# A change to a kernel

A Trainium2 kernel in Tile. Each change is traced through the code before it is run; then its result is given, and at the end why.

## The inputs

From the reference program:

~~~python
D_MODEL = 1024
BATCH = 1
SEQ = 256
DEPTH = 2
DEC_BATCH = 1
DEC_SEQ = 32
PAST_LEN = 256
CHUNK = 64
N_META = 16
WINDOW = 128
WINDOW_CHUNKS = WINDOW // CHUNK
SWA_CACHE = min(WINDOW, PAST_LEN)
ATTN_HEADS = 8
ATTN_KV_HEADS = 2
HEAD_DIM = 64
GROUP = ATTN_HEADS // ATTN_KV_HEADS
ATTN_SCALE = HEAD_DIM ** -0.5
RET_HEADS = 8
RET_DK = 64
RET_DV = 64
ATTN_WIDTH = ATTN_HEADS * HEAD_DIM
KV_WIDTH = ATTN_KV_HEADS * HEAD_DIM
RET_QK_WIDTH = RET_HEADS * RET_DK
RET_V_WIDTH = RET_HEADS * RET_DV
MIX_WIDTH = ATTN_WIDTH + RET_V_WIDTH
IN_WIDTH = ATTN_WIDTH + 2 * KV_WIDTH + 2 * RET_QK_WIDTH + 2 * RET_V_WIDTH
SPLIT_POINTS = (ATTN_WIDTH,
                ATTN_WIDTH + KV_WIDTH,
                ATTN_WIDTH + 2 * KV_WIDTH,
                ATTN_WIDTH + 2 * KV_WIDTH + RET_QK_WIDTH,
                ATTN_WIDTH + 2 * KV_WIDTH + 2 * RET_QK_WIDTH,
                ATTN_WIDTH + 2 * KV_WIDTH + 2 * RET_QK_WIDTH + RET_V_WIDTH)
D_FF = 2816
ROPE_BASE = 10000.0
def setup_inputs(seed: int = 0) -> dict:
    key = jax.random.key(seed)
    ks = jax.random.split(key, 20)
    def nrm(k, shape, scale):
        return scale * jax.random.normal(k, shape, jnp.float32)
    def gain(k, shape):
        return 1.0 + 0.1 * jax.random.normal(k, shape, jnp.float32)
    return {
        'x_prompt': nrm(ks[0], (BATCH, SEQ, D_MODEL), 1.0),
        'x_sample': nrm(ks[1], (DEC_BATCH, DEC_SEQ, D_MODEL), 1.0),
        'cache_swa_k': nrm(ks[2], (DEPTH, DEC_BATCH, SWA_CACHE, ATTN_KV_HEADS, HEAD_DIM), 1.0),
        'cache_swa_v': nrm(ks[3], (DEPTH, DEC_BATCH, SWA_CACHE, ATTN_KV_HEADS, HEAD_DIM), 1.0),
        'state_ret': nrm(ks[4], (DEPTH, DEC_BATCH, RET_HEADS, RET_DK, RET_DV), 1.0),
        'meta_tokens': nrm(ks[5], (N_META, D_MODEL), 1.0),
        'w_in': nrm(ks[6], (DEPTH, D_MODEL, IN_WIDTH), D_MODEL ** -0.5),
        'w_out': nrm(ks[7], (DEPTH, MIX_WIDTH, D_MODEL), MIX_WIDTH ** -0.5),
        'attn_sinks': nrm(ks[8], (DEPTH, ATTN_HEADS), 0.5),
        'ffn1_w_in': nrm(ks[9], (DEPTH, D_MODEL, 2 * D_FF), D_MODEL ** -0.5),
        'ffn1_w_out': nrm(ks[10], (DEPTH, D_FF, D_MODEL), D_FF ** -0.5),
        'ffn2_w_in': nrm(ks[11], (DEPTH, D_MODEL, 2 * D_FF), D_MODEL ** -0.5),
        'ffn2_w_out': nrm(ks[12], (DEPTH, D_FF, D_MODEL), D_FF ** -0.5),
        'norm_ffn1_pre': gain(ks[13], (DEPTH, D_MODEL)),
        'norm_ffn1_post': gain(ks[14], (DEPTH, D_MODEL)),
        'norm_mix_pre': gain(ks[15], (DEPTH, D_MODEL)),
        'norm_mix_post': gain(ks[16], (DEPTH, D_MODEL)),
        'norm_ffn2_pre': gain(ks[17], (DEPTH, D_MODEL)),
        'norm_ffn2_post': gain(ks[18], (DEPTH, D_MODEL)),
        'final_norm': gain(ks[19], (D_MODEL,)),
    }
def setup_inputs(seed=0):
    import zlib
    import numpy as np
    out = dict(_drawn_inputs(seed))
    spreads = {}
    factors = {'attn_sinks': 8.0}
    for name, (base, spread) in spreads.items():
        noise = np.random.default_rng([zlib.crc32(name.encode()), seed]).standard_normal(out[name].shape)
        drawn = base * np.exp(spread * noise) if base else spread * noise
        out[name] = __import__('jax').numpy.asarray(drawn.astype(out[name].dtype))
    for name, factor in factors.items():
        out[name] = (out[name] * factor).astype(out[name].dtype)
    return out
~~~

## The kernel

This version passes the check below. Parts that the changes do not touch are left out, as marked.

~~~python
from contextlib import ExitStack
import numpy as np
import concourse.bass as bass
import concourse.tile as tile
from concourse import mybir
from concourse._compat import with_exitstack
F32 = mybir.dt.float32
F32R = mybir.dt.float32r
ACTF = mybir.ActivationFunctionType
ALU = mybir.AluOpType
AXX = mybir.AxisListType.X
P = 128
DM = 1024
KD = DM // P
DEPTH = 2
NMETA = 16
SEQ = 256
DEC = 32
CH = 64
N = NMETA + SEQ + DEC
SA = NMETA + SEQ
DFF = 2816
KF = DFF // P
INW = 2816
H = 8
HD = 64
TEND = SEQ + CH
EPS = 1e-6
TT = ((0, 128), (128, 128), (256, 48))
C_RK, C_RQ, C_RV, C_Q, C_K, C_G = 1280, 768, 1792, 0, 512, 2304
WIN = {1: (0, 80), 2: (0, 144), 3: (16, 208), 4: (80, 272)}
VP = {"E": (0, 80), "F": (80, 144), "G": (16, 144), "I": (144, 272), "S": (272, 304)}
PIECES = {1: (("E", 80),), 2: (("E", 80), ("F", 64)), 3: (("G", 128), ("I", 64)), 4: (("F", 64), ("I", 128))}
BUFS = 10
AHEAD = 8
RAWS = 4
def shape_tables():
    pos = np.concatenate([np.arange(CH - NMETA, TEND), np.arange(DEC)]).astype(np.float64)
    f = 10000.0 ** (-np.arange(HD // 2, dtype=np.float64) / (HD // 2))
    fr = np.tile(f, 4)
# ... lines 41 to 49 left out
    same = ((key >= 256) & (key < SA) & (qi < SA)) | ((key >= SA) & (qi >= SA))
# ... lines 51 to 70 left out
def tile_hybrid_step(ctx, tc, I, O):
    nc = tc.nc
    PE, ACT, DVE, POOL, SP = nc.tensor, nc.scalar, nc.vector, nc.gpsimd, nc.sync
    const = ctx.enter_context(tc.tile_pool(name="const", bufs=1))
    wp = ctx.enter_context(tc.tile_pool(name="wp", bufs=1))
    ap = ctx.enter_context(tc.tile_pool(name="ap", bufs=1))
    ps = ctx.enter_context(tc.tile_pool(name="ps", bufs=8, space=bass.MemoryType.PSUM))
    ctx.enter_context(tc.manual_schedule())
    def bank():
        return ps.tile([P, 512], F32, tag="bk", name="bk")
    chunks = []
    def ch_ffn_in(w):
        v = w.rearrange("(k p) (s c) -> p k s c", p=P, s=2)
        for g in range(KF // 2):
            for kk in range(KD // 2):
                chunks.append((v[:, 2 * kk:2 * kk + 2, :, g * 256:(g + 1) * 256], dict(k=2, s=2)))
    def ch_cols(w, c0, nk):
        v = w.rearrange("(k p) c -> p k c", p=P)
        for kk in range(nk // 2):
            chunks.append((v[:, 2 * kk:2 * kk + 2, c0:c0 + 512], dict(k=2)))
    def ch_pair(w, c0):
        v = w.rearrange("(k p) c -> p k c", p=P)
        for kk in range(KD // 4):
            chunks.append((v[:, 4 * kk:4 * kk + 4, c0:c0 + 256], dict(k=4)))
    def ch_qkv(w):
        v = w[:, 0:1024].rearrange("(k p) (s c) -> p k s c", p=P, s=2)
        for kk in range(KD // 2):
            chunks.append((v[:, 2 * kk:2 * kk + 2, :, 0:256], dict(k=2, s=2)))
    for l in range(DEPTH):
        ch_ffn_in(I["ffn1_w_in"][l])
        ch_cols(I["ffn1_w_out"][l], 0, KF)
        ch_cols(I["ffn1_w_out"][l], 512, KF)
        ch_qkv(I["w_in"][l])
        for c0 in (C_Q + 256, C_RK, C_RQ, C_RV, C_RK + 256, C_RQ + 256, C_RV + 256, C_G, C_G + 256):
            ch_pair(I["w_in"][l], c0)
        ch_cols(I["w_out"][l], 0, KD)
        ch_cols(I["w_out"][l], 512, KD)
        ch_ffn_in(I["ffn2_w_in"][l])
        ch_cols(I["ffn2_w_out"][l], 0, KF)
        ch_cols(I["ffn2_w_out"][l], 512, KF)
    raws, split = {}, {}
    st = {"dma": 0, "split": 0, "use": 0, "free": 0, "hold": False, "ramp": 0}
    def load_to(c):
        while st["dma"] < min(c, len(chunks)):
            src, dims = chunks[st["dma"]]
            r = wp.tile([P, 1024], F32, tag="raw", bufs=RAWS, name="raw")
            if "s" in dims:
                v = r.rearrange("p (k s c) -> p k s c", **dims)
                for s in range(2):
                    SP.dma_start(out=v[:, :, s], in_=src[:, :, s])
            else:
                SP.dma_start(out=r.rearrange("p (k c) -> p k c", **dims), in_=src)
            raws[st["dma"]] = r
            st["dma"] += 1
    def split_one():
        i = st["split"]
        load_to(i // 2 + 1)
        r = raws[i // 2][:, (i % 2) * 512:(i % 2) * 512 + 512]
        hi = wp.tile([P, 512], F32R, tag="hi", bufs=BUFS, name="hi")
        lo = wp.tile([P, 512], F32R, tag="lo", bufs=BUFS, name="lo")
        ACT.activation(out=hi, in_=r, func=ACTF.Copy)
        DVE.tensor_tensor(out=lo, in0=r, in1=hi.bitcast(F32), op=ALU.subtract)
        split[i] = (hi, lo)
        if i % 2:
            raws.pop(i // 2)
        st["split"] += 1
        load_to((i + 1) // 2 + RAWS)
    def advance(most=2):
        while most and st["split"] < min(st["free"] + AHEAD, 2 * len(chunks)) and not st["hold"]:
            split_one()
            most -= 1
    def piece():
        i = st["use"]
        st["use"] += 1
        while st["split"] <= i:
            split_one()
        return split.pop(i)
    threads = {"a": [], "r": []}
    clock = [0.0]
    later = []
    A, R = threads["a"], threads["r"]
    popped = {"a": 0.0, "r": 0.0}
    def tick(ns):
        clock[0] += ns
        advance()
        while later and later[0][0] <= clock[0]:
            later.pop(0)[1]()
        for nm, q in threads.items():
            if q and clock[0] - popped[nm] >= q[0][1]:
                fn, gap = q.pop(0)
                popped[nm] = clock[0]
                fn()
    def flush():
        while later:
            later.pop(0)[1]()
        while threads["a"] or threads["r"]:
            for q in threads.values():
                if q:
                    q.pop(0)[0]()
    def mm3(out, w, c, xh, xl, first, last):
        hi, lo = w
        a, b = hi[:, c * P:(c + 1) * P], lo[:, c * P:(c + 1) * P]
        PE.matmul(out=out, lhsT=a, rhs=xh, start=first, stop=False)
        PE.matmul(out=out, lhsT=b, rhs=xh, start=False, stop=False)
        PE.matmul(out=out, lhsT=a, rhs=xl, start=False, stop=last)
    def group4(nk, xh, xl, n, order, done):
        bk = [bank() for _ in range(4)]
        for k in range(nk - 4):
            w = piece()
            for m in range(4):
                mm3(bk[m][:, :n], w, m, xh(k), xl(k), k == 0, False)
            st["free"] += 1
            tick(1550)
        ws = [piece() for _ in range(4)]
        for i, m in enumerate(order):
            for j in range(4):
                k = nk - 4 + j
                mm3(bk[m][:, :n], ws[j], m, xh(k), xl(k), k == 0, k == nk - 1)
            done(m, bk)
            if i == 3:
                st["free"] += 4
            tick(1550)
        return bk
    def group2(xh, xl, n, done):
        bk = [bank() for _ in range(2)]
        for k in range(4):
            if k % 2 == 0:
                w = piece()
            for m in range(2):
                mm3(bk[m][:, :n], w, (k % 2) * 2 + m, xh(k), xl(k), k == 0, False)
            st["free"] += k % 2
            tick(775)
        ws = [piece() for _ in range(2)]
        for m in range(2):
            for k in range(4, 8):
                mm3(bk[m][:, :n], ws[(k - 4) // 2], (k % 2) * 2 + m, xh(k), xl(k), False, k == 7)
                if k == 5:
                    tick(775)
            done(m, bk)
            if m == 1:
                st["free"] += 2
            tick(775)
    def cload(name, shape, eng=ACT):
        t = const.tile(shape, F32, name="c_" + name)
        eng.dma_start(out=t, in_=I[name])
        return t
    xtok = []
    load_to(1)
    ident = cload("ident", [P, P])
    with tc.tile_pool(name="xin", bufs=1, reuse_waits="tile") as xin:
        for t, (t0, tn) in enumerate(TT):
            xt = xin.tile([P, DM], F32, name=f"xt{t}")
            if t == 0:
                ACT.dma_start(out=xt[0:NMETA], in_=I["meta_tokens"])
                ACT.dma_start(out=xt[NMETA:P], in_=I["x_prompt"][0, 0:P - NMETA])
            elif t == 1:
                ACT.dma_start(out=xt, in_=I["x_prompt"][0, P - NMETA:2 * P - NMETA])
            else:
                ACT.dma_start(out=xt[0:NMETA], in_=I["x_prompt"][0, 2 * P - NMETA:SEQ])
                ACT.dma_start(out=xt[NMETA:tn], in_=I["x_sample"][0])
            xtok.append(xt)
        load_to(4)
        gr = xin.tile([P, P], F32, name="gr")
        gnames = ["norm_ffn1_pre", "norm_ffn1_post", "norm_mix_pre", "norm_mix_post", "norm_ffn2_pre", "norm_ffn2_post"]
        for i, nm in enumerate(gnames):
            POOL.dma_start(out=gr[16 * i:16 * i + 16], in_=I[nm].rearrange("l (k p) -> (l k) p", p=P))
        ones = const.tile([P, P], F32, name="ones")
        DVE.memset(ones, 1.0)
        epst = const.tile([P, 1], F32, name="epst")
        DVE.memset(epst, EPS)
        gcol = const.tile([P, 96], F32, name="gcol")
        x = ap.tile([P, KD, N], F32, tag="x", name="x")
# ... lines 243 to 260 left out
    def gain(i, l, k):
        c = 16 * i + 8 * l + k
        return gcol[:, c:c + 1]
    rot = cload("rot", [P, 2, N], POOL)
    kdec = cload("kdec", [P, 4, H], POOL)
    gqt = cload("gq", [P, 4, DEC], POOL)
    fin = cload("fin", [P, 8], POOL)
    blk = cload("blk", [P, P], POOL)
    sinkp = const.tile([P, DEPTH, 4], F32, name="sinkp")
    sinks = const.tile([P, DEPTH, 2], F32, name="sinks")
    sinkm = const.tile([P, 2], F32, name="sinkm")
    sk = I["attn_sinks"]
    def sink_ap(off, dims):
        return bass.AP(tensor=sk.tensor, offset=off, ap=dims)
    for par in range(2):
        POOL.dma_start(out=sinkp[64 * par:64 * par + 64], in_=sink_ap(par, [[0, 64], [8, DEPTH], [2, 4]]))
    for b, h0 in enumerate((0, 2, 1, 3)):
        POOL.dma_start(out=sinks[32 * b:32 * b + 32], in_=sink_ap(h0, [[0, 32], [8, DEPTH], [4, 2]]))
        POOL.dma_start(out=sinkm[16 * b:16 * b + 16], in_=sink_ap(h0, [[0, 16], [4, 2]]))
    nsinkp = const.tile([P, DEPTH, 4], F32, name="nsinkp")
    nsinks = const.tile([P, DEPTH, 2], F32, name="nsinks")
    nsinkm = const.tile([P, 2], F32, name="nsinkm")
    def new_act():
        return [ap.tile([P, 4, N], F32R, tag="act", bufs=4, name="act") for _ in range(4)]
    def act_hi(k, ua, pre):
        ACT.activation(out=ua[k // 4][:, k % 4, T0:], in_=x[:, k, T0:], func=ACTF.Copy, scale=gain(*pre, k))
    def act_lo(k, ua, pre):
        DVE.scalar_tensor_tensor(out=ua[2 + k // 4][:, k % 4, T0:], in0=x[:, k, T0:], scalar=gain(*pre, k),
                                 in1=ua[k // 4][:, k % 4, T0:].bitcast(F32), op0=ALU.mult, op1=ALU.subtract)
    def stat_sq(k, acc):
        sq = ap.tile([P, N], F32, tag="sq", bufs=2, name="sq")
        ACT.activation(out=sq[:, T0:], in_=x[:, k, T0:], func=ACTF.Square)
        if k == 0:
            POOL.tensor_copy(acc[:, T0:], sq[:, T0:])
        else:
            POOL.tensor_tensor(out=acc[:, T0:], in0=acc[:, T0:], in1=sq[:, T0:], op=ALU.add)
    def small(name, tag=None, bufs=1):
        return ap.tile([P, N], F32, tag=tag or name, bufs=bufs, name=name)
    def pre_norm(pre, prev):
        ua = new_act()
        acc = small("acc")
        rb = small("rb")
        for k in range(KD + 1):
            if k < KD:
                if prev:
                    prev.step(k)
                act_hi(k, ua, pre)
            if k:
                act_lo(k - 1, ua, pre)
                stat_sq(k - 1, acc)
        st["hold"] = True
        def stats():
            b = bank()
            PE.matmul(out=b[:, T0:N], lhsT=ones, rhs=acc[:, T0:], start=True, stop=True)
            sd = small("sd")
            if prev is None:
                ACT.activation(out=sd[:, T0:], in_=b[:, T0:N], func=ACTF.Sqrt, scale=1.0 / DM, bias=epst)
            else:
                DVE.scalar_tensor_tensor(out=sd[:, T0:], in0=b[:, T0:N], scalar=1.0 / DM, in1=prev.se[:, T0:], op0=ALU.mult,
                                         op1=ALU.add)
                ACT.activation(out=sd[:, T0:], in_=sd[:, T0:], func=ACTF.Sqrt)
            DVE.reciprocal(out=rb[:, T0:], in_=sd[:, T0:])
            st["hold"] = False
        return (lambda k: ua[k // 4][:, k % 4, T0:]), (lambda k: ua[2 + k // 4][:, k % 4, T0:]), rb, stats
    T0 = 0
    class Post:
        def __init__(self, post):
            self.post = post
            self.yg = ap.tile([P, 4, N], F32, tag="act", bufs=4, name="yg")
            self.acc = small("acc")
            self.b2 = None
            self.last = None
        def done0(self, m, bk):
            y = bk[m][:, :N - T0]
            sq = ap.tile([P, N], F32, tag="sq", bufs=2, name="sq")
            ACT.activation(out=sq[:, T0:], in_=y, func=ACTF.Square)
            DVE.tensor_scalar(out=self.yg[:, m, T0:], in0=y, scalar1=gain(*self.post, m), scalar2=None, op0=ALU.mult)
            if m == 0:
                POOL.tensor_copy(self.acc[:, T0:], sq[:, T0:])
            else:
                POOL.tensor_tensor(out=self.acc[:, T0:], in0=self.acc[:, T0:], in1=sq[:, T0:], op=ALU.add)
        def done1(self, m, bk):
            self.bk = bk
            y = bk[m][:, :N - T0]
            sq = ap.tile([P, N], F32, tag="sq", bufs=2, name="sq")
            ACT.activation(out=sq[:, T0:], in_=y, func=ACTF.Square)
            if m < 3:
                POOL.tensor_tensor(out=self.acc[:, T0:], in0=self.acc[:, T0:], in1=sq[:, T0:], op=ALU.add)
            else:
                self.last = sq
        def finish(self):
            b = bank()
            PE.matmul(out=b[:, T0:N], lhsT=ones, rhs=self.acc[:, T0:], start=True, stop=False)
            PE.matmul(out=b[:, T0:N], lhsT=ones, rhs=self.last[:, T0:], start=False, stop=True)
            s = small("s")
            se = small("se")
            ACT.activation(out=s[:, T0:], in_=b[:, T0:N], func=ACTF.Sqrt, scale=1.0 / DM, bias=epst)
            self.s, self.se = s, se
        def step(self, k):
            DVE.tensor_tensor(out=x[:, k, T0:], in0=x[:, k, T0:], in1=self.s[:, T0:], op=ALU.mult)
            if k < 4:
                DVE.tensor_tensor(out=x[:, k, T0:], in0=x[:, k, T0:], in1=self.yg[:, k, T0:], op=ALU.add)
            else:
                DVE.scalar_tensor_tensor(out=x[:, k, T0:], in0=self.bk[k - 4][:, :N - T0], scalar=gain(*self.post, k),
                                         in1=x[:, k, T0:], op0=ALU.mult, op1=ALU.add)
            if k == KD - 1:
                ACT.activation(out=self.se[:, T0:], in_=self.s[:, T0:], func=ACTF.Square, scale=EPS ** 0.5)
        def unscale(self):
            rs = small("rs")
            DVE.reciprocal(out=rs[:, T0:], in_=self.s[:, T0:])
            for k in range(KD):
                POOL.tensor_tensor(out=x[:, k, T0:], in0=x[:, k, T0:], in1=rs[:, T0:], op=ALU.mult)
    def ffn(pre, post, prev, last=False):
        xh, xl, rb, stats = pre_norm(pre, prev)
        n = N - T0
        with tc.tile_pool(name="ffn", bufs=1, reuse_waits="tile") as fp:
            hh = [fp.tile([P, N], F32R, name=f"hh{j}") for j in range(KF)]
            hl = [fp.tile([P, N], F32R, name=f"hl{j}") for j in range(KF)]
            state = {}
            def pair(g, j, bk):
                a = 2 * g + j
                tg = fp.tile([P, N], F32, tag="tg", bufs=2, name="tg")
                sg = fp.tile([P, N], F32, tag="sg", bufs=2, name="sg")
                tu = fp.tile([P, N], F32, tag="tu", bufs=2, name="tu")
                DVE.tensor_tensor(out=tg[:, T0:], in0=bk[j][:, :n], in1=rb[:, T0:], op=ALU.mult)
                ACT.activation(out=sg[:, T0:], in_=tg[:, T0:], func=ACTF.Silu)
                DVE.tensor_tensor(out=tu[:, T0:], in0=bk[2 + j][:, :n], in1=rb[:, T0:], op=ALU.mult)
                DVE.tensor_tensor(out=tu[:, T0:], in0=tu[:, T0:], in1=sg[:, T0:], op=ALU.mult)
                ACT.activation(out=hh[a][:, T0:], in_=tu[:, T0:], func=ACTF.Copy)
                DVE.tensor_tensor(out=hl[a][:, T0:], in0=tu[:, T0:], in1=hh[a][:, T0:].bitcast(F32), op=ALU.subtract)
            held = []
            def done(g):
                def f(m, bk):
                    if g == 0:
                        if m >= 2:
                            held.append((g, m - 2, bk))
                    elif m >= 2:
                        for h in held:
                            pair(*h)
                        held.clear()
                        pair(g, m - 2, bk)
                return f
            for g in range(KF // 2):
                if g == 1:
                    stats()
                    if prev:
                        prev.unscale()
                group4(KD, xh, xl, n, (0, 2, 1, 3), done(g))
            p = Post(post)
            hx, lx = (lambda k: hh[k][:, T0:]), (lambda k: hl[k][:, T0:])
            group4(KF, hx, lx, n, range(4), p.done0)
            ACT.preload_act_table(ACTF.Sqrt)
            group4(KF, hx, lx, n, range(4), p.done1)
            if not last:
                p.finish()
        return p
    def mixer(l, prev):
        nonlocal T0
        lastl = l == DEPTH - 1
        xh, xl, rb, stats = pre_norm((2, l), prev)
        with tc.tile_pool(name="mix", bufs=1, reuse_waits="tile") as mp:
            def tl(name, shape, dt=F32, tag=None, bufs=1):
                return mp.tile(shape, dt, tag=tag or name, bufs=bufs, name=name)
# ... lines 424 to 434 left out
            qs = tl("qs", [P, 2, 2, 2, DEC])
            POOL.memset(qr, 0.0)
            POOL.memset(qb, 0.0)
            POOL.memset(qs, 0.0)
            qm = None
            if not lastl:
                qm = tl("qm", [P, 2, 2, 2, NMETA])
                POOL.memset(qm, 0.0)
            at = [tl(f"at{i}", [P, 496]) for i in range(3)]
            for a in at:
                POOL.memset(a[:, SA:N], 0.0)
            kr = tl("kr", [P, 4, N])
            vt = tl("vt", [P, 3, 4 * P])
# ... lines 448 to 457 left out
            def rot_tables():
                DVE.tensor_tensor(out=cr, in0=rot, in1=rb.rearrange("p (o t) -> p o t", o=1).to_broadcast([P, 2, N]),
                                  op=ALU.mult)
# ... lines 461 to 471 left out
                def add():
                    if dst is kr:
                        DVE.tensor_tensor(out=kr[:, 2 * i:2 * i + 2], in0=t1, in1=t3, op=ALU.add)
                    else:
                        for par in range(2):
                            s = slice(64 * par, 64 * par + 64)
                            DVE.tensor_tensor(out=qr[s, 2 * i:2 * i + 2, par], in0=t1[s], in1=t3[s], op=ALU.add)
                return add
            held = {}
            def done_rot(i, dst):
                def f(m, bk):
                    if m == 1:
                        later.append((clock[0] + 3100, rotate(bk, i, dst)))
                return f
            def k_state(p):
                c = {}
                def tr():
                    b = bank()
                    for t, o in enumerate((0, P, N - P)):
                        PE.transpose(out=b[:, t * P:(t + 1) * P], in_=kr[:, p, o:o + P], identity=ident)
                    k2 = tl("k2", [P, 4, P], bufs=2)
                    c["k2"] = k2
                    v4 = lambda a: a.rearrange("p t (h d) -> p t h d", h=2)
                    src = b[:, 0:3 * P].rearrange("p (t c) -> p t c", t=3)
                    def kx(i0, i1):
                        return kdec[:, i0:i1, 2 * p:2 * p + 2].rearrange("p t (h o) -> p t h o", o=1).to_broadcast(
                            [P, i1 - i0, 2, HD])
                    DVE.tensor_tensor(out=v4(k2[:, 0:3]), in0=v4(src), in1=kx(0, 3), op=ALU.mult)
                    DVE.tensor_tensor(out=v4(k2[:, 3:4]), in0=v4(src[:, 2:3]), in1=kx(3, 4), op=ALU.mult)
                def mm():
                    b = bank()
                    k2 = c["k2"]
                    for t in range(3):
                        PE.matmul(out=b[:, 0:P], lhsT=k2[:, t], rhs=vt[:, t, p * P:(p + 1) * P], start=t == 0, stop=t == 2)
                    PE.matmul(out=b[:, P:2 * P], lhsT=k2[:, 3], rhs=vt[:, 2, p * P:(p + 1) * P], start=True, stop=True)
                    for par in range(2):
                        s = slice(64 * par, 64 * par + 64)
                        DVE.tensor_copy(stt[s, 0, p], b[s, 64 * par:64 * par + 64])
                        DVE.scalar_tensor_tensor(out=stt[s, 1, p], in0=s0[s, p], scalar=fin[s, 4 + p:5 + p],
                                                 in1=b[s, P + 64 * par:P + 64 * par + 64], op0=ALU.mult, op1=ALU.add)
                return tr, mm
            def state_out():
# ... lines 514 to 520 left out
                for q in range(4):
                    o = q ^ 1
                    SP.dma_start(out=sc[32 * q:32 * q + 32], in_=sb[32 * o:32 * o + 32])
                POOL.tensor_tensor(out=sa, in0=sa, in1=sc, op=ALU.add)
                for w, o in enumerate(("prompt_ret", "sample_ret")):
                    POOL.dma_start(out=O[o][l, 0].rearrange("(q two) d e -> (two d) q e", two=2), in_=sa[:, w])
            def done_rv(i):
                def f(m, bk):
                    zr = tl("zr", [P, N], bufs=2)
                    p = 2 * i + m
                    DVE.tensor_tensor(out=zr, in0=bk[m][:, :N], in1=rb, op=ALU.mult)
                    def tr():
                        b = bank()
                        for t, o in enumerate((0, P, N - P)):
                            PE.transpose(out=b[:, t * P:(t + 1) * P], in_=zr[:, o:o + P], identity=ident)
                        ACT.activation(out=vt[:, :, p * P:(p + 1) * P],
                                       in_=b[:, 0:3 * P].rearrange("p (t c) -> p t c", t=3), func=ACTF.Copy)
                    R.append((tr, 775))
                    if m == 1:
                        queue_ret(i)
                return f
            def ret_scores(h):
                p, par = divmod(h, 2)
                b = bank()
                q = qr[:, p, par]
                PE.matmul(out=b[:, 0:SA], lhsT=kr[:, p, 0:P], rhs=q[:, 0:SA], start=True, stop=True)
                PE.matmul(out=b[:, SA:320], lhsT=kr[:, p, N - P:N], rhs=q[:, 256:N], start=True, stop=True)
                PE.matmul(out=b[:, 320:464], lhsT=kr[:, p, P:2 * P], rhs=q[:, P:SA], start=True, stop=True)
                a = at[h % 3]
                DVE.tensor_tensor(out=a[:, 0:SA], in0=b[:, 0:SA], in1=dec[:, h, 48:320], op=ALU.mult)
                DVE.tensor_tensor(out=a[:, N:496], in0=b[:, SA:464], in1=dec[:, h, 0:192], op=ALU.mult)
            oba = {}
            osb = tl("osb", [P, 4, N])
            def ret_out(h):
# ... lines 555 to 559 left out
                c = slice(h * HD, h * HD + HD)
                PE.matmul(out=o[:, 0:N], lhsT=vt[:, 0, c], rhs=a[:, 0:N], start=True, stop=False)
                PE.matmul(out=o[:, P:SA], lhsT=vt[:, 1, c], rhs=a[:, 352:496], start=False, stop=False)
                PE.matmul(out=o[:, 256:N], lhsT=vt[:, 2, c], rhs=a[:, N:352], start=False, stop=False)
                PE.matmul(out=o[:, SA:N], lhsT=s0[:, p], rhs=qg[:, p, par], start=False, stop=True)
                if par == 1:
                    ACT.activation(out=osb[:, p], in_=oba[p][:, 0:N], func=ACTF.Copy)
            def queue_ret(i):
                def g():
                    pr = slice(2 * i, 2 * i + 2)
                    DVE.tensor_tensor(out=qg[:, pr], in0=qr[:, pr, :, SA:N],
                                      in1=gqt[:, pr].rearrange("p q (o t) -> p q o t", o=1).to_broadcast([P, 2, 2, DEC]),
                                      op=ALU.mult)
                    ret_scores(4 * i)
                R.append((g, 0))
                for h in range(4 * i + 1, 4 * i + 5):
                    if h < 4 * i + 4:
                        R.append((lambda h=h: ret_scores(h), 0))
                    R.append((lambda h=h: ret_out(h - 1), 0))
                    if h % 2:
                        kst = k_state(h // 2)
                    else:
                        R.append((lambda h=h: norm(h // 2 - 1), 0))
                    R.append((kst[1 - h % 2], 0))
                if i == 1:
                    R.append((state_out, 0))
            def norm(p):
                o = osb[:, p]
                sq = ap.tile([P, N], F32, tag="sq", bufs=2, name="sq")
                ACT.activation(out=sq, in_=o, func=ACTF.Square)
                b = bank()
                PE.matmul(out=b[:, 0:N], lhsT=blk, rhs=sq, start=True, stop=True)
                sd = tl("gsd", [P, N], bufs=2)
                ACT.activation(out=sd, in_=b[:, 0:N], func=ACTF.Sqrt, scale=1.0 / HD, bias=epst)
                DVE.reciprocal(out=sd, in_=sd)
                POOL.tensor_tensor(out=o, in0=o, in1=sd, op=ALU.mult)
            def done_kv(m, bk):
                if m == 0:
# ... lines 598 to 605 left out
                    def tr():
# ... lines 607 to 615 left out
                        DVE.tensor_copy(kc, b[:, 2 * P:4 * P].rearrange("p (g c) -> p g c", g=2))
                        POOL.dma_start(out=O["prompt_swa_k"][l, 0].rearrange("t g d -> t (g d)"), in_=kt[:, 0])
                        POOL.dma_start(out=O["sample_swa_k"][l, 0, P - DEC:P].rearrange("t g d -> t (g d)"), in_=kt[0:DEC, 1])
                    A.append((tr, 775))
                else:
                    zv = tl("zv", [P, N])
                    DVE.tensor_tensor(out=zv, in0=bk[1][:, :N], in1=rb, op=ALU.mult)
                    def tr():
                        b = bank()
                        b2 = bank()
                        for i, nm in enumerate(VP):
# ... lines 627 to 630 left out
                                DVE.tensor_copy(vpc[nm][0:e - a], dst)
                            else:
                                ACT.activation(out=vpc[nm][0:e - a], in_=dst, func=ACTF.Copy)
                        POOL.dma_start(out=O["prompt_swa_v"][l, 0].rearrange("t g d -> t (g d)"), in_=vpc["I"])
                        POOL.dma_start(out=O["sample_swa_v"][l, 0, P - DEC:P].rearrange("t g d -> t (g d)"), in_=vpc["S"][0:DEC])
                    A.append((tr, 775))
            def done_q(g):
                def f(m, bk):
                    y = bk[m]
                    for par in range(2):
                        s = slice(64 * par, 64 * par + 64)
                        DVE.tensor_tensor(out=qb[s, g, m, :, par], in0=y[s, NMETA:SA].rearrange("p (c t) -> p c t", c=4),
                                          in1=rb[s, NMETA:SA].rearrange("p (c t) -> p c t", c=4), op=ALU.mult)
                        DVE.tensor_tensor(out=qs[s, g, par, m], in0=y[s, SA:N], in1=rb[s, SA:N], op=ALU.mult)
                        if qm is not None:
                            DVE.tensor_tensor(out=qm[s, g, par, m], in0=y[s, 0:NMETA], in1=rb[s, 0:NMETA], op=ALU.mult)
                    if m == 1:
                        queue_attn(g)
                return f
            def softmax(S, rows, nk, nb, sink, nsink):
                pt = tl("pt", [P, 2, 192], bufs=2)
                sm = tl("sm", [P, 8, 2], bufs=4)
                r = slice(0, rows)
                mx, nm, es, dn, rd = (sm[r, i, 0:nb] for i in range(5))
                DVE.tensor_reduce(out=mx, in_=S, axis=AXX, op=ALU.max)
                DVE.scalar_tensor_tensor(out=nm, in0=mx, scalar=-0.125, in1=nsink, op0=ALU.mult, op1=ALU.min)
                DVE.tensor_tensor(out=es, in0=nm, in1=sink, op=ALU.add)
                for j in range(nb):
                    ACT.activation(out=pt[r, j, 0:nk], in_=S[:, j], func=ACTF.Exp, scale=0.125, bias=nm[:, j:j + 1],
                                   accum_out=dn[:, j:j + 1])
                ACT.activation(out=es, in_=es, func=ACTF.Exp)
                def norm():
                    DVE.tensor_tensor(out=dn, in0=dn, in1=es, op=ALU.add)
                    DVE.reciprocal(out=rd, in_=dn)
                    for j in range(nb):
                        DVE.tensor_scalar(out=pt[r, j, 0:nk], in0=pt[r, j, 0:nk], scalar1=rd[:, j:j + 1], scalar2=None,
                                          op0=ALU.mult)
                return pt, norm
            def attn_unit(g, c, obk):
                k0, k1 = WIN[c]
                nk = k1 - k0
                e = {}
                def scores():
                    b = bank()
                    v = b.rearrange("p (j n) -> p j n", j=2)
                    for j in range(2):
                        PE.matmul(out=v[:, j, 0:nk], lhsT=qb[:, g, j, c - 1].rearrange("p a t -> p (a t)"), rhs=kd[:, g, k0:k1],
                                  start=True, stop=True)
                    e["pt"], e["norm"] = softmax(v[:, :, 0:nk], P, nk, 2, sinkP[:, 2 * g:2 * g + 2], ia[0][:, 2 * g:2 * g + 2])
                def trans():
                    e["norm"]()
# ... lines 682 to 684 left out
                    for i, (nm, n) in enumerate(PIECES[c]):
                        for j in range(2):
                            PE.transpose(out=b[0:n, (2 * i + j) * P:(2 * i + j + 1) * P], in_=e["pt"][:, j, o:o + n],
                                         identity=ident)
                        src = b[0:n, 2 * i * P:(2 * i + 2) * P].rearrange("p (j t) -> p j t", j=2)
# ... lines 690 to 695 left out
                def pv():
                    if c == 1:
                        obk.append(bank())
                    ob = obk[0].rearrange("p (j t) -> p j t", j=2)
                    np_ = len(PIECES[c])
                    for i, (nm, n) in enumerate(PIECES[c]):
                        for par in range(2):
# ... lines 703 to 710 left out
            def side_unit(q, n, t0, sink, nsink, meta):
                e = {}
                rows = 4 * n
                nk = NMETA if meta else P + DEC
                def scores():
                    b = bank()
                    v = b.rearrange("p (g n) -> p g n", g=2)
                    for g in range(2):
                        w = q[:, g].rearrange("p a b t -> p (a b t)")
                        if meta:
                            PE.matmul(out=v[0:rows, g, 0:nk], lhsT=w, rhs=kd[:, g, 0:NMETA], start=True, stop=True)
                        else:
                            PE.matmul(out=v[0:rows, g, 0:P], lhsT=w, rhs=kc[:, g], start=True, stop=True)
                            PE.matmul(out=v[0:rows, g, P:nk], lhsT=w, rhs=kd[:, g, SA:N], start=True, stop=True)
                    e["pt"], e["norm"] = softmax(v[0:rows, :, 0:nk], rows, nk, 2, sink, nsink)
                def trans():
                    e["norm"]()
                    b = bank()
                    pT = tl("pT", [P, 2, 2, P], bufs=2)
                    pcs = ((0, NMETA),) if meta else ((0, P), (P, DEC))
                    for i, (o, m) in enumerate(pcs):
                        for g in range(2):
                            PE.transpose(out=b[0:m, (2 * i + g) * P:(2 * i + g) * P + rows], in_=e["pt"][0:rows, g, o:o + m],
                                         identity=ident[0:rows, 0:rows])
                        DVE.tensor_copy(pT[0:m, i, :, 0:rows],
                                        b[0:m, 2 * i * P:(2 * i + 2) * P].rearrange("p (g t) -> p g t", g=2)[:, :, 0:rows])
                    e["pT"], e["pcs"] = pT, pcs
                def pv():
                    ob = bank()[:, 0:4 * n].rearrange("p (j t) -> p j t", j=4)
                    pcs = e["pcs"]
                    for g in range(2):
                        for par in range(2):
                            for i, (o, m) in enumerate(pcs):
                                src = vpc["E"] if meta else (cv.rearrange("p g d -> p (g d)") if i == 0 else vpc["S"])
                                PE.matmul(out=ob[64 * par:64 * par + 64, 2 * g:2 * g + 2],
                                          lhsT=src[0:m, g * HD:g * HD + HD],
                                          rhs=e["pT"][0:m, i, g, 2 * n * par:2 * n * par + 2 * n], start=i == 0,
                                          stop=i == len(pcs) - 1)
                    dh, dl = mh[0][:, :, t0:t0 + n], ml[0][:, :, t0:t0 + n]
                    ACT.activation(out=dh, in_=ob, func=ACTF.Copy)
                    DVE.tensor_tensor(out=dl, in0=ob, in1=dh.bitcast(F32), op=ALU.subtract)
                return scores, trans, pv
            def queue_attn(g):
                obk = []
                us = [attn_unit(g, c, obk) for c in (1, 2, 3, 4)]
                if g == 1:
                    us.append(side_unit(qs, DEC, SA, sinkS, ia[1], False))
                    if qm is not None:
                        us.append(side_unit(qm, NMETA, 0, sinkm[0:64], nsinkm[0:64], True))
                n = len(us)
                for i in range(n + 2):
                    if i < n:
                        A.append((us[i][0], 0))
                    if 1 <= i <= n:
                        A.append((us[i - 1][1], 0))
                    if i >= 2:
                        A.append((us[i - 2][2], 0))
            zgs = []
            def done_g(i):
                def f(m, bk):
                    if m == 0:
                        zgs.append(tl("zg", [P, 2, N], tag="t1", bufs=2))
                    DVE.tensor_tensor(out=zgs[i][:, m, T0:], in0=bk[m][:, :N - T0], in1=rb[:, T0:], op=ALU.mult)
                return f
            def gate_out():
                mh[1] = ap.tile([P, 4, N], F32R, tag="act", bufs=4, name="act")
                ml[1] = ap.tile([P, 4, N], F32R, tag="act", bufs=4, name="act")
                for p in range(4):
                    zg, o = zgs[p // 2][:, p % 2, T0:], osb[:, p, T0:]
                    ACT.activation(out=zg, in_=zg, func=ACTF.Silu)
                    DVE.tensor_tensor(out=o, in0=o, in1=zg, op=ALU.mult)
                    ACT.activation(out=mh[1][:, p, T0:], in_=o, func=ACTF.Copy)
                    DVE.tensor_tensor(out=ml[1][:, p, T0:], in0=o, in1=mh[1][:, p, T0:].bitcast(F32), op=ALU.subtract)
            if l == 0:
                for a, b_ in ((nsinkp, sinkp), (nsinks, sinks), (nsinkm[0:64], sinkm[0:64])):
                    DVE.tensor_scalar(out=a, in0=b_, scalar1=-1.0, scalar2=None, op0=ALU.mult)
            first = group4(KD, xh, xl, N, (2, 3, 0, 1), lambda m, bk: None)
            stats()
            done_kv(0, first[2:])
# ... lines 790 to 793 left out
            prev.unscale()
            group2(xh, xl, N, done_q(1))
            for i in range(2):
                group2(xh, xl, N, done_rot(i, kr))
                group2(xh, xl, N, done_rot(i, qr))
                group2(xh, xl, N, done_rv(i))
            if lastl:
                T0 = NMETA
            n = N - T0
            group2(xh, xl, n, done_g(0))
            group2(xh, xl, n, done_g(1))
            flush()
            gate_out()
            p = Post((3, l))
            ox, lx = (lambda k: mh[k // 4][:, k % 4, T0:]), (lambda k: ml[k // 4][:, k % 4, T0:])
            group4(KD, ox, lx, n, range(4), p.done0)
            ACT.preload_act_table(ACTF.Sqrt)
            group4(KD, ox, lx, n, range(4), p.done1)
            p.finish()
        return p
    for l in range(DEPTH):
        for nm in "kv":
            POOL.dma_start(out=O["sample_swa_" + nm][l, 0, 0:P - DEC], in_=I["cache_swa_" + nm][l, 0, DEC:P])
    prev = None
    for l in range(DEPTH):
# ... lines 819 to 823 left out
    with tc.tile_pool(name="fin", bufs=1, reuse_waits="tile") as fp:
        gf = fp.tile([P, DM], F32, name="gf")
        POOL.dma_start(out=gf, in_=bass.AP(tensor=I["final_norm"].tensor, offset=0, ap=[[0, P], [1, DM]]))
        acc = small("acc")
        for k in range(KD):
            p.step(k)
            stat_sq(k, acc)
        b = bank()
        PE.matmul(out=b[:, T0:N], lhsT=ones, rhs=acc[:, T0:], start=True, stop=True)
        ms = small("rb")
        DVE.scalar_tensor_tensor(out=ms[:, T0:], in0=b[:, T0:N], scalar=1.0 / DM, in1=p.se[:, T0:], op0=ALU.mult, op1=ALU.add)
        sd = small("sd")
        ACT.activation(out=sd[:, T0:], in_=ms[:, T0:], func=ACTF.Sqrt)
        DVE.reciprocal(out=sd[:, T0:], in_=sd[:, T0:])
        for k in range(KD):
            DVE.tensor_tensor(out=x[:, k, T0:], in0=x[:, k, T0:], in1=sd[:, T0:], op=ALU.mult)
        for t, (t0, tn) in enumerate(((NMETA, P), (NMETA + P, P), (SA, DEC))):
            yo = fp.tile([P, DM], F32, tag="yo", bufs=2, name="yo")
# ... lines 842 to 849 left out
_INS = ["x_prompt", "x_sample", "cache_swa_k", "cache_swa_v", "state_ret", "meta_tokens", "w_in", "w_out", "attn_sinks",
        "ffn1_w_in", "ffn1_w_out", "ffn2_w_in", "ffn2_w_out", "norm_ffn1_pre", "norm_ffn1_post", "norm_mix_pre",
        "norm_mix_post", "norm_ffn2_pre", "norm_ffn2_post", "final_norm"]
_OUTS = [("y_prompt", (1, 256, 1024)), ("y_sample", (1, 32, 1024)), ("prompt_swa_k", (2, 1, 128, 2, 64)),
         ("prompt_swa_v", (2, 1, 128, 2, 64)), ("prompt_ret", (2, 1, 8, 64, 64)), ("sample_swa_k", (2, 1, 128, 2, 64)),
         ("sample_swa_v", (2, 1, 128, 2, 64)), ("sample_ret", (2, 1, 8, 64, 64))]
def kernel(**inputs):
    import concourse.bacc as _bacc
    import concourse.tile as _tile
    from concourse.bass_utils import run_bass_kernel_spmd as _run
    nc = _bacc.Bacc("TRN2", target_bir_lowering=False, num_devices=1)
    arrays, I, O = {}, {}, {}
    given = {name: np.ascontiguousarray(inputs[name]) for name in _INS}
    given.update(shape_tables())
    for name, a in given.items():
        arrays[f"in_{name}_dram"] = a
        I[name] = nc.dram_tensor(f"in_{name}_dram", a.shape, mybir.dt.from_np(a.dtype), kind="ExternalInput").ap()
    for i, (name, shape) in enumerate(_OUTS):
        O[name] = nc.dram_tensor(f"out_{i}_dram", shape, F32, kind="ExternalOutput").ap()
    with _tile.TileContext(nc) as tc:
        tile_hybrid_step(tc, I, O)
    r = _run(nc, [arrays], core_ids=[0])
    return tuple(r.results[0][f"out_{i}_dram"] for i in range(len(_OUTS)))
~~~

## The check

Each version is built for the chip and then run in the instruction-level simulator with its race detector on. The run must end, and the outputs must be finite and agree with the reference within bounds. A version can fail by a data race, a semaphore race, a deadlock, NaN or inf, wrong values, a read of memory that it has not written, or a refusal by the build. The simulator fills memory that was never written with NaN and refuses most reads of bytes that still belong to an earlier tile. Tile gives a tile its slot at its first write; tiles of one tag take their slots in the order in which the code first writes them, while other ready work may be reordered; a deadlock over slots is found when the kernel is built.

## Change 1, to the kernel above

~~~diff
--- before.py
+++ after.py
@@ -109,7 +109,7 @@
         ch_cols(I["ffn2_w_out"][l], 0, KF)
         ch_cols(I["ffn2_w_out"][l], 512, KF)
     raws, split = {}, {}
-    st = {"dma": 0, "split": 0, "use": 0, "free": 0, "hold": False, "ramp": 0}
+    st = {"dma": 0, "split": 0, "use": 0, "free": 0, "cap": 1 << 30, "ramp": 0}
     def load_to(c):
         while st["dma"] < min(c, len(chunks)):
             src, dims = chunks[st["dma"]]
@@ -136,7 +136,7 @@
         st["split"] += 1
         load_to((i + 1) // 2 + RAWS)
     def advance(most=2):
-        while most and st["split"] < min(st["free"] + AHEAD, 2 * len(chunks)) and not st["hold"]:
+        while most and st["split"] < min(st["free"] + AHEAD, 2 * len(chunks)) and st["split"] < st["cap"]:
             split_one()
             most -= 1
     def piece():
@@ -175,40 +175,37 @@
         PE.matmul(out=out, lhsT=a, rhs=xl, start=False, stop=last)
     def group4(nk, xh, xl, n, order, done):
         bk = [bank() for _ in range(4)]
-        for k in range(nk - 4):
+        for k in range(nk - 2):
             w = piece()
             for m in range(4):
                 mm3(bk[m][:, :n], w, m, xh(k), xl(k), k == 0, False)
             st["free"] += 1
             tick(1550)
-        ws = [piece() for _ in range(4)]
+        ws = [piece() for _ in range(2)]
         for i, m in enumerate(order):
-            for j in range(4):
-                k = nk - 4 + j
+            for j in range(2):
+                k = nk - 2 + j
                 mm3(bk[m][:, :n], ws[j], m, xh(k), xl(k), k == 0, k == nk - 1)
             done(m, bk)
             if i == 3:
-                st["free"] += 4
-            tick(1550)
+                st["free"] += 2
+            tick(775)
         return bk
     def group2(xh, xl, n, done):
         bk = [bank() for _ in range(2)]
-        for k in range(4):
+        for k in range(6):
             if k % 2 == 0:
                 w = piece()
             for m in range(2):
                 mm3(bk[m][:, :n], w, (k % 2) * 2 + m, xh(k), xl(k), k == 0, False)
             st["free"] += k % 2
             tick(775)
-        ws = [piece() for _ in range(2)]
+        w = piece()
         for m in range(2):
-            for k in range(4, 8):
-                mm3(bk[m][:, :n], ws[(k - 4) // 2], (k % 2) * 2 + m, xh(k), xl(k), False, k == 7)
-                if k == 5:
-                    tick(775)
+            for k in range(6, 8):
+                mm3(bk[m][:, :n], w, (k % 2) * 2 + m, xh(k), xl(k), False, k == 7)
             done(m, bk)
-            if m == 1:
-                st["free"] += 2
+            st["free"] += m
             tick(775)
     def cload(name, shape, eng=ACT):
         t = const.tile(shape, F32, name="c_" + name)
@@ -308,7 +305,7 @@
             if k:
                 act_lo(k - 1, ua, pre)
                 stat_sq(k - 1, acc)
-        st["hold"] = True
+        st["cap"] = st["use"] + 12
         def stats():
             b = bank()
             PE.matmul(out=b[:, T0:N], lhsT=ones, rhs=acc[:, T0:], start=True, stop=True)
@@ -320,7 +317,7 @@
                                          op1=ALU.add)
                 ACT.activation(out=sd[:, T0:], in_=sd[:, T0:], func=ACTF.Sqrt)
             DVE.reciprocal(out=rb[:, T0:], in_=sd[:, T0:])
-            st["hold"] = False
+            st["cap"] = 1 << 30
         return (lambda k: ua[k // 4][:, k % 4, T0:]), (lambda k: ua[2 + k // 4][:, k % 4, T0:]), rb, stats
     T0 = 0
     class Post:
@@ -357,7 +354,11 @@
             ACT.activation(out=s[:, T0:], in_=b[:, T0:N], func=ACTF.Sqrt, scale=1.0 / DM, bias=epst)
             self.s, self.se = s, se
         def step(self, k):
-            DVE.tensor_tensor(out=x[:, k, T0:], in0=x[:, k, T0:], in1=self.s[:, T0:], op=ALU.mult)
+            if k == 0:
+                for j in range(4, KD):
+                    POOL.tensor_tensor(out=x[:, j, T0:], in0=x[:, j, T0:], in1=self.s[:, T0:], op=ALU.mult)
+            if k < 4:
+                DVE.tensor_tensor(out=x[:, k, T0:], in0=x[:, k, T0:], in1=self.s[:, T0:], op=ALU.mult)
             if k < 4:
                 DVE.tensor_tensor(out=x[:, k, T0:], in0=x[:, k, T0:], in1=self.yg[:, k, T0:], op=ALU.add)
             else:
@@ -489,7 +490,7 @@
                     b = bank()
                     for t, o in enumerate((0, P, N - P)):
                         PE.transpose(out=b[:, t * P:(t + 1) * P], in_=kr[:, p, o:o + P], identity=ident)
-                    k2 = tl("k2", [P, 4, P], bufs=2)
+                    k2 = tl("k2", [P, 4, P])
                     c["k2"] = k2
                     v4 = lambda a: a.rearrange("p t (h d) -> p t h d", h=2)
                     src = b[:, 0:3 * P].rearrange("p (t c) -> p t c", t=3)
@@ -648,7 +649,7 @@
                         queue_attn(g)
                 return f
             def softmax(S, rows, nk, nb, sink, nsink):
-                pt = tl("pt", [P, 2, 192], bufs=2)
+                pt = tl("pt", [P, 2, 192], bufs=3)
                 sm = tl("sm", [P, 8, 2], bufs=4)
                 r = slice(0, rows)
                 mx, nm, es, dn, rd = (sm[r, i, 0:nb] for i in range(5))
@@ -758,13 +759,13 @@
                     if qm is not None:
                         us.append(side_unit(qm, NMETA, 0, sinkm[0:64], nsinkm[0:64], True))
                 n = len(us)
-                for i in range(n + 2):
+                for i in range(n + 3):
                     if i < n:
                         A.append((us[i][0], 0))
-                    if 1 <= i <= n:
-                        A.append((us[i - 1][1], 0))
-                    if i >= 2:
-                        A.append((us[i - 2][2], 0))
+                    if 2 <= i < n + 2:
+                        A.append((us[i - 2][1], 0))
+                    if i >= 3:
+                        A.append((us[i - 3][2], 0))
             zgs = []
             def done_g(i):
                 def f(m, bk):
~~~

### Trace

1. Hunks in order.
 - `st`: `hold` becomes `cap`, starting at 1<<30.
 - `advance`: the test is now `st["split"] < st["cap"]` (tags `hi`, `lo`, `raw`).
 - `group4`: the last 2 pieces are kept instead of 4, and ticks in the tail are 775.
 - `group2`: 6 k steps, then one kept piece.
 - `pre_norm`: cap is `use + 12`, lifted in `stats`.
 - `Post.step`: x[:, 4..7] times `s` moves to POOL, all at k == 0.
 - `k2` goes from 2 slots to 1; `pt` from 2 to 3.
 - `queue_attn`: trans lags scores by two steps, pv by three.

2. Are pieces and k indices still matched? In `group4`, nk=8, k=0..5 take one piece each, and the tail takes two with k=6,7; `start` is true at k == 0 only, `stop` at k == nk-1. For nk=22 the loop runs 0..19 and the tail covers 20,21. In `group2`, w is taken at k=0,2,4 and once more for 6,7, four pieces, as two `ch_pair` chunks give. Column block `(k % 2) * 2 + m` matches a half chunk of two k by 256 columns. Each m has its own bank, so a `start` in one does not clear another's bits (the Trainium skill, PSUM page: a first matmul clears the bank by quadrant). The accumulation is complete.

3. Do `free` and the slots of `hi`/`lo` stay consistent? `group4` adds nk-2 and then 2; `group2` adds 1 at k=1,3,5 and `m` at m=1, so 4. `advance` splits at most index free+7, whose slot belonged to piece free-3, consumed by matmuls already emitted. In a tail, `use` reaches free+2 at most, so `piece()` needs index free+1. Ten slots suffice. `free` is raised only after the last emitted matmul on the piece. Closed.

4. Could the loosened hold make a cycle? With U = `use` at `pre_norm`, the tick after k=0 permits split < U+9, and later up to U+12. Such a split on ACT and DVE waits for matmuls already emitted, which need `act_hi`/`act_lo`, emitted earlier still. `stats` comes after the group and no split waits on it. `raw`: after split i loads reach chunk (i+1)//2+3, reusing chunk (i+1)//2-1, whose last split is at most i and so already emitted. The cap never limits `piece()`. No cycle.

5. `Post.step`. At k=0 POOL writes x[:, 4..7] = x*s. Both operands and the output are SBUF, fp32, same partitions, so legal for GpSimd. `self.s` is written in `finish`, before any step. Is x[:, 4] scaled once? The DVE multiply is now under `if k < 4`; for k=4 the `scalar_tensor_tensor` adds bank times gain to the POOL result. Once each. Order between POOL and DVE is a tracked dependency through tile x.
 POOL neighbours: `stat_sq(0)` copies into acc after the four multiplies, which wait only for ACT's `s`. ACT waits for a free `sq` slot from POOL, but `s` is earlier in ACT's program. No loop. `unscale` also reads x and s on POOL, later. Successive Pool instructions here stay in each core's own partitions, so the Trainium skill's GPSIMD warning on cross-core reads is not met. The final section calls `p.step(k)` from k=0 in order, with T0=16 on both sides.

6. `k2` with one slot. R receives, for h=1, `kst[0]` (tr); h=2, `kst[1]` (mm); h=3, a new tr; h=4, its mm. Thus tr0, mm0, tr1, mm1, and the second write follows the only readers of the first in emission. DVE waits for PE, and PE's mm0 waits only on earlier work. The same holds for i=1.

7. `queue_attn` by hand, n=4: i=0 s0; i=1 s1; i=2 s2,t0; i=3 s3,t1,p0; i=4 t2,p1; i=5 t3,p2; i=6 p3. The condition `2 <= i < n + 2` emits trans for 0..3, and i=3..6 emits pv 0..3, none missing. With n=6 the last trip i=8 emits p5.
 `pt`: at s2 the tiles 0,1,2 are live, then t0 ends tile 0; s3 takes the slot of tile 0, whose last reader is emitted. Three slots are exactly enough; two would have blocked s2. `sm` has four slots for at most three live tiles. At the seam of g=0 and g=1 the queue is drained in order, so no tile of g=0 remains.
 `pT` in `side_unit`: trans still precedes pv of the previous unit by one place, so two live, as its `bufs=2` gives. The `attn_unit` trans and pv are partly left out; their distance is unaltered.

8. PSUM banks: does holding `obk[0]` from p0 to p3 run out of 8? For n=6, after p0 come s4,t2,p1,s5,t3,p2,t4,p3, hence five new banks, plus the two of a `group2` starting in that stretch: seven, before p3. The old order had s3,t2,s4,t3,s5,t4 there, six. So the hold is shorter in banks. Scores banks are read by `softmax` in the same call, so the longer lag to trans keeps no bank. Ticks per `group2` stay 6+2=8.

9. Does the altered tick timing move a deferred read past its data? `later` fires at +3100: the tick after done, then k=0,1,2 of the next group, so qr and kr are added well before `done_rv` queues `queue_ret`. In `done_rv`, m=0 appends tr with a 775 gap and the tick directly after pops it when the queue is free. `zr` has two slots; the third is written in the next rv group, when the first two trs, which head the queue, are out. `flush` empties both queues before `gate_out`. The shifted `group4` ticks in ffn meet empty queues. `rotate`'s body is left out.

10. Space: `pt` adds 1536 B per partition, `k2` gives back 2048 B. The sum falls.

11. Weighing: every new emission order still has writers ahead of readers and freeing readers ahead of slot reuse. The riskiest access is s2's write of the third `pt` tile before t0 has read the first, closed by `bufs=3` together with t0 preceding s3. Next is x[:, 4..7] on POOL, closed by the `k < 4` guard. The residue of doubt lies in the left-out parts of `attn_unit`. The forecast is a pass.

Verdict before the run: it passes the check (chance of passing: 90 in 100).

### Result

The version passed the check.

## Why change 1 passed

A near version deadlocked:

~~~text
DeadlockException: Deadlock detected!
Tile pt_3268 (needed by I-3273, InstActivation from kernel.py::660) is waiting for a slot of tag 'pt' (without tag= or offset=, a tile's tag is its name) of pool 'mix' (bufs=2); all of that tag's slots are held by pt_3228, pt_3251.
Tile raw_3334 (needed by I-3335, InstDMACopy from kernel.py::122) is waiting for a slot of tag 'raw' (without tag= or offset=, a tile's tag is its name) of pool 'wp' (bufs=4); all of that tag's slots are held by raw_3069, raw_3172, raw_3199, raw_3246.
If the tiles on a line above must be live at the same time, raise bufs= for their tag or give some of them another tag.
  line 870, in kernel: with _tile.TileContext(nc) as tc:
~~~

From that version to this one:

~~~diff
--- before.py
+++ after.py
@@ -491,5 +491,5 @@
                     for t, o in enumerate((0, P, N - P)):
                         PE.transpose(out=b[:, t * P:(t + 1) * P], in_=kr[:, p, o:o + P], identity=ident)
-                    k2 = tl("k2", [P, 4, P], bufs=2)
+                    k2 = tl("k2", [P, 4, P])
                     c["k2"] = k2
                     v4 = lambda a: a.rearrange("p t (h d) -> p t h d", h=2)
@@ -650,5 +650,5 @@
                 return f
             def softmax(S, rows, nk, nb, sink, nsink):
-                pt = tl("pt", [P, 2, 192], bufs=2)
+                pt = tl("pt", [P, 2, 192], bufs=3)
                 sm = tl("sm", [P, 8, 2], bufs=4)
                 r = slice(0, rows)
~~~

The change makes `trans` trail `scores` by two places: the queue runs s0, s1, s2, t0, s3, t1. Each `softmax` writes a new `pt`, and its last readers are in that unit's `trans`. At s2 three `pt` tiles are therefore live. `pt = tl("pt", [P, 2, 192], bufs=3)` gives each a slot, and s3 takes the slot that t0 frees.

The near version had this order with `bufs=2`. Its message says so: pt_3268, needed by an InstActivation (likely the Exp of a third unit), waits while pt_3228 and pt_3251 hold both slots. The way the cycle closes is likely this: ACT stands at that Exp, so the hi copies behind it in ACT's order, which `manual_schedule` fixes, do not run; DVE's `lo` subtract emitted before t0's `norm` needs such a copy, so t0 never frees a slot. The stalled raw_3334 fits, since raw slots free only after splits. The message does not name that chain.

Before change 1 the order was s1, t0, s2, so at most two `pt` tiles were live and two slots sufficed. The rule comes from the message: tiles live at the same time need as many slots.

The trace in hindsight. Step 7 decided it: its queue order for n=4, three live `pt` tiles at s2, and "two would have blocked s2" is just what the near run shows. One clause of step 5 is false: in `unscale` POOL reads x and `rs`, not `s`; it is the DVE `reciprocal` that reads `self.s`. The verdict does not rest on it.

The rechecked numbers hold: free+7 against free-3, U+9, five banks against six, 3100 after four ticks, 1536 and 2048 bytes. Step 8's total of seven new banks counts nothing from the R queue or `rotate`. Steps 7, 8 and 9 rest partly on left-out lines of `attn_unit` and `rotate`; so does step 5's "`self.s` is written in `finish`, before any step" for the last Post, because `ffn` skips `finish` when `last` is set. The pass settles these doubts for the simulator; the chip was not run.

To carry over. When a change delays a consumer stage in a software pipeline, write out the new emission order and count, for each tag, the tiles that must be live at the same time; `bufs` must reach that count, or some of them need another tag.
